# A change to a kernel

A Trainium2 kernel in raw Bass. Each change is traced through the code before it is run; then its result is given, and at the end why.

## The inputs

From the reference program:

~~~python
D_MODEL = 2048
BATCH = 1
SEQ = 256
DEPTH = 1
CONV_DIM = D_MODEL
CONV_WIDTH = 3
GDN_K_HEADS = 16
GDN_V_HEADS = 32
GDN_K_DIM = D_MODEL // GDN_K_HEADS
GDN_V_DIM = D_MODEL // GDN_V_HEADS
GDN_QK_WIDTH = GDN_K_HEADS * GDN_K_DIM
GDN_V_WIDTH = GDN_V_HEADS * GDN_V_DIM
GDN_CONV_WIDTH = 4
GDN_CHUNK = 64
FOX_HEADS = 16
FOX_DIM = D_MODEL // FOX_HEADS
FOX_WIDTH = FOX_HEADS * FOX_DIM
Q_BLOCK = 128
D_FF = 4 * D_MODEL
LN_EPS = 1e-5
NORM_EPS = 1e-6
DEEPNORM_ALPHA = (2 * DEPTH) ** 0.25
DEEPNORM_BETA = (8 * DEPTH) ** -0.25
SPLIT_SIZES = (CONV_DIM, CONV_DIM, CONV_DIM,
               GDN_QK_WIDTH, GDN_QK_WIDTH, GDN_V_WIDTH, GDN_V_WIDTH,
               GDN_V_HEADS, GDN_V_HEADS,
               FOX_WIDTH, FOX_WIDTH, FOX_WIDTH, FOX_HEADS,
               D_MODEL, D_MODEL, D_MODEL)
IN_WIDTH = sum(SPLIT_SIZES)
kernel_name = 'hybrid_conv_gdn_fox_gated_merge_deepnorm_adaln'
~~~

The reference program's inputs, by name, type and shape:

~~~text
x: float32 [1, 256, 2048]
c: float32 [1, 2048]
w_ada: float32 [1, 2048, 12288]
b_ada: float32 [1, 12288]
w_in: float32 [1, 2048, 26704]
conv_w: float32 [1, 3, 2048]
gdn_conv_w: float32 [1, 4, 6144]
gdn_a_log: float32 [1, 32]
gdn_dt_bias: float32 [1, 32]
gdn_norm_w: float32 [1, 64]
fox_f_bias: float32 [1, 16]
w_branch_a: float32 [1, 2048, 2048]
w_branch_b: float32 [1, 2048, 2048]
w_branch_c: float32 [1, 2048, 2048]
w_o: float32 [1, 2048, 2048]
ln1_g: float32 [1, 2048]
ln1_b: float32 [1, 2048]
w_ff1: float32 [1, 2048, 8192]
w_ff2: float32 [1, 8192, 2048]
ln2_g: float32 [1, 2048]
ln2_b: float32 [1, 2048]
~~~

## The kernel

This version passes the check below. Parts that the changes do not touch are left out, as marked.

~~~python
import concourse.bass as bass
from concourse import mybir
from contextlib import ExitStack
import math
F32 = mybir.dt.float32
F32R = mybir.dt.float32r
ALU = mybir.AluOpType
ACT = mybir.ActivationFunctionType
P = 128
S = 256
MT = S // P
D = 2048
KT = D // P
NC = 512
NCH = D // NC
BPC = NC // P
UK = 2
UPJ = KT // UK
RAWS = 4
# ... lines 20 to 23 left out
VH = 32
# ... lines 25 to 27 left out
VPC = NC // DV
QH = MT * VPC // KPC
BK = 16
NBK = P // BK
LEVELS = (4, 5)
TAPS_A, TAPS_G = 3, 4
LN_EPS, NORM_EPS = 1e-5, 1e-6
LOG_TERMS = 8
ALPHA = 2.0 ** 0.25
BIG = 1e30
NMOD = 6 * NCH
NMOD_FIRST = 2 * NCH
OFF_CB, OFF_CC, OFF_CH = 0, D, 2 * D
OFF_GQ, OFF_GK, OFF_GV, OFF_GZ = 3 * D, 4 * D, 5 * D, 6 * D
OFF_BA = 7 * D
OFF_FQ = 7 * D + 2 * VH
OFF_FK, OFF_FV, OFF_F = OFF_FQ + D, OFF_FQ + 2 * D, OFF_FQ + 3 * D
OFF_MA = OFF_F + FH
NSM = 2 * VH + FH
FIRST_GROUPS = 4
FIRST_W = UPJ // FIRST_GROUPS
MAIN_JOBS = (OFF_GQ, OFF_GK, OFF_GV, OFF_GZ, OFF_FQ, OFF_FK, OFF_FV, OFF_CC, OFF_CH, OFF_CB)
J_GQ, J_GK, J_GV, J_GZ, J_FQ, J_FK, J_FV, J_CC, J_CH, J_CB = range(10)
MAIN_UNITS = len(MAIN_JOBS) * UPJ
# ... lines 52 to 58 stand in the diff
MERGE_COLUMNS = MERGE_STEP * UPJ * UK
R_MAIN = NMOD_FIRST * UPJ
R_MERGE = R_MAIN + NCH * MAIN_RAW
R_OUT = R_MERGE + MERGE_UNITS + MMODS * UPJ
R_FF = R_OUT + NCH * UPJ
J_MERGE = NCH * len(MAIN_JOBS)
J_OUT = J_MERGE + 3 * NCH * 2
J_FF = J_OUT + NCH
FFQ = DFF // D
FF_JOBS = 2 * NCH
MOD_BANK = (0, 3)
AT_LAST, AT_SSQ, AT_GV, AT_KK, AT_LOW = 2, 46, 52, (56, 59), 62
AT_TOK, AT_BLOCKS, AT_MOD0, AT_INVERSE, AT_FQ = 67, 67, 70, 75, 82
AT_W, AT_D = (86, 91), (88, 93)
AT_Y, AT_Z, AT_X, AT_O = (95, 102), (96, 103), (98, 105), (99, 106)
AT_KS, AT_FK = 100, 108
# ... lines 75 to 81 stand in the diff
        for m in range(UPJ):
            if half == 0 and g and m == UPJ // 2:
                for u in range(FIRST_W):
                    yield "w", FIRST_W * (g - 1) + u, 0
            yield "m", n, m
    for u in range(FIRST_W):
        yield "w", FIRST_W * (FIRST_GROUPS - 1) + u, 0
# ... lines 89 to 94 stand in the diff
    return MOD_AFTER.index(u) if u in MOD_AFTER else None
def raw_place(u):
    return u + sum(mod_after(v) is not None for v in range(min(u, MAIN_UNITS)))
def merge_mod_after(u):
    if u == LEAD:
        return 0
    return u // MERGE_STEP if LEAD < u < MERGE_UNITS and u % MERGE_STEP == MERGE_STEP - 1 else None
def merge_place(u):
    return u + sum(merge_mod_after(v) is not None for v in range(u))
def plain_place(u):
    return u
class Signal:
    def __init__(self, sem, per):
        self.sem, self.per, self.made = sem, per, 0
    def value(self, i, k):
        return i * self.per + k
class Order:
    def __init__(self, eng, sem):
        self.eng, self.sem, self.base, self.i, self.pad, self.n, self.last = eng, sem, 0, 0, 0, 0, None
    def begin(self, i, pad):
        self.i, self.pad, self.n, self.last = i, pad, 0, None
    def do(self, ins, sig=None, k=None):
        if sig is None:
# ... lines 118 to 127 left out
    def after(self):
        if self.last is not None:
            self.eng.wait_ge(self.last[0], self.last[1])
            self.last = None
# ... lines 132 to 140 left out
def layer_program(nc, x, c, w_ada, b_ada, w_in, conv_w, gdn_conv_w, gdn_a_log, gdn_dt_bias,
# ... lines 142 to 144 left out
    with ctx:
# ... lines 146 to 156 left out
        raw = sb("raw", [P, RAWS, UK, NC])
# ... lines 158 to 203 left out
        c_act = sb("c_act", [P, KT])
# ... lines 205 to 209 left out
        heads = sb("heads", [P, 5, MT, VH])
# ... lines 211 to 260 left out
        bank = [ctx.enter_context(nc.psum_tensor(f"bank{p}", [P, NC], F32)) for p in range(4)]
        def signal(name, per=1):
            return Signal(ctx.enter_context(nc.semaphore(name)), per)
        raw_ready = [signal(f"raw_ready{s}") for s in range(RAWS)]
# ... lines 265 to 269 left out
        c_in, x_in, p_in, g_in, ws_in, ln_in, stored, slots_granted, beta_out, beta_in, decay_out = (
            signal(n) for n in ("c_in", "x_in", "p_in", "g_in", "ws_in", "ln_in", "stored", "slots_granted",
                                "beta_out", "beta_in", "decay_out"))
# ... lines 273 to 275 left out
        N = {}
        for name, per in dict(
                ident_made=1, masks_made=1, c_turned_in=1, c_made=1, x_turned=1, x_copied=1, rows_turned=1, rows_in=1,
                macc_first=1, mcol_first=1, mod_first=1, raw_summed=1, row_in=1, u_even=1, u_odd=1,
                u_hi_made=1, u_lo_made=1, small_done=1, small_in=1, small_neg=1, small_exp=1, small_sp=1, logs_made=1,
                beta_made=1, beta_turned=1, sums_done=1, sums_in=1, decay_left=1, heads_made=1, ln_var=1, ln_rstd=1, out_made=1,
# ... lines 282 to 309 left out
            for other in met:
                if other != me:
                    eng.wait_ge(met[other].sem, n)
        def second_halves(t, l):
            return t.rearrange("p q (b h c) -> p q b h c", h=2, c=1 << l)[:, :, :, 1, :]
        def change(h, l):
            return bank[h][:, 0:QH * P // 2].rearrange("p (q b c) -> p q b c", q=QH, c=1 << l)
        def r_cols(at, r):
            return slice(at + r * DV, at + (r + 1) * DV)
        def head(h):
            return slice(h * P, (h + 1) * P)
        def u2(g, which):
            t = u2_ring[:, g % U2, :]
            return t.rearrange("p (a b) -> p a b", a=2) if which == 2 else t[:, which * S:(which + 1) * S]
        def job_wait(eng, j):
            eng.wait_ge(units_used.sem, j * UPJ + (PARTS + UPJ))
        @block.sync
        def _(sp):
            def load(r, rl, src, k0, col):
                if not isinstance(col, int):
                    col = sp.snap(col)
                if not isinstance(k0, int):
                    k0 = sp.snap(k0)
# ... lines 333 to 340 stand in the diff
            def load_beta(h, t):
                if h == t == 0:
                    sp.wait_ge(beta_out.sem, 16)
                src = beta_d[t, :, :].rearrange("(i h r) (b c) -> h r b i c", i=NCH, r=2, c=BK)[h]
                src = src.rearrange("r b i c -> (r b) i c")
                at = (h * MT + t) * 2 * NBK
                sp.dma_start(beta_b[at:at + 2 * NBK, :, :], src).then_inc(beta_in.sem, 16)
            for r, (kind, n, m) in enumerate(FIRST):
                if kind == "m":
                    load(r, r, w_ada_t, UK * m, first_chunk(n) * NC)
                else:
                    load(r, r, w_in_t, UK * n, MAIN_JOBS[0])
            for i in range(NCH):
                r = 0
                if i == 0:
                    for m in FIRST_MODS:
                        load(R_MAIN + UPJ + m, UPJ + m, w_ada_t, UK * m, NMOD_FIRST * NC)
                    r = UPJ + len(FIRST_MODS)
                for u in range(UPJ if i == 0 else 0, MAIN_UNITS):
                    load(i * MAIN_RAW + (R_MAIN + r), r, w_in_t, UK * (u % UPJ), i * NC + MAIN_JOBS[u // UPJ])
                    r += 1
                    if i == 0 and u >= BETA_UNIT and u < BETA_UNIT + KPC * MT:
                        load_beta(*divmod(u - BETA_UNIT, MT))
# ... lines 364 to 369 left out
            for g in range(MERGES):
                b, i = divmod(g, NCH)
# ... lines 372 to 379 left out
            with sp.Fori(0, NCH // 2) as i:
                for u in range(2 * UPJ):
                    load(i * (2 * UPJ) + (R_OUT + u), u, w_o_t, UK * (u % UPJ), i * (2 * NC) + u // UPJ * NC)
            with sp.Fori(0, FFQ) as q:
# ... lines 384 to 392 left out
            for m in range(MT):
                sp.wait_ge(N["out_made"].sem, m + 1)
                sp.dma_start(out[0, m * P:(m + 1) * P, :], x1[:, m, :]).then_inc(stored.sem, 16)
            sp.wait_ge(stored.sem, 16 * MT)
# ... lines 397 to 463 left out
        def _(act):
            o = Order(act, own["act"])
            a = nc.scalar
            def activate(dst, src, func, name=None, k=None, **kw):
                o.do(a.activation(dst, src, func, **kw), N[name] if name else None, k)
            def hi_unit(n, u, r, rl):
                act.wait_ge(raw_ready[rl % RAWS].sem, r)
                act.wait_ge(units_used.sem, n + 1)
                a.activation(w_hi[:, u % PARTS, :, :], raw[:, rl % RAWS, :, :], ACT.Copy).then_inc(hi_ready.sem, 1)
            def slots(i, units, unit0, raws, raw0, place, count):
                def one():
                    s = count[0]
                    count[0] += 1
                    if s % 2 and s // 2 < units:
                        u = s // 2 + LEAD
                        rl = place(u)
                        hi_unit(i * units + (unit0 + u), u, i * (16 * raws // RAWS) + 16 * ((raw0 + rl) // RAWS + 1), rl)
                def go_on(times=1):
                    for _ in range(times):
                        one()
                return go_on
            act.dma_start(rows[0:KT, 4, :], c[0].rearrange("(r p) -> r p", p=P)).then_inc(c_in.sem, 16)
            o.begin(0, 80)
            act.wait_ge(N["c_turned_in"].sem, 1)
            activate(c_act[:, :], bank[1][:, 0:KT], ACT.Silu, "c_made", 1)
            act.dma_start(x_sb[:, :, :], x[0].rearrange("(m p) n -> p m n", p=P)).then_inc(x_in.sem, 16)
            act.dma_start(rows[0:6 * KT, 0, :], b_ada[0].rearrange("(r p) -> r p", p=P)).then_inc(p_in.sem, 16)
            for n, src in enumerate((ln1_g, ln1_b)):
                act.dma_start(rows[KT * (n + 1):KT * (n + 2), 4, :], src[0].rearrange("(r p) -> r p", p=P)).then_inc(p_in.sem, 16)
            taps_rows = gdn_conv_w[0].rearrange("w (r p) -> (w r) p", p=P)
            for h in range(2):
                act.dma_start(rows[0:96, 1 + h, :], taps_rows[96 * h:96 * h + 96, :]).then_inc(p_in.sem, 16)
            act.dma_start(rows[0:TAPS_A * KT, 3, :], conv_w[0].rearrange("w (r p) -> (w r) p", p=P)).then_inc(p_in.sem, 16)
            for at, n, src in ((0, VH, gdn_a_log), (VH, VH, gdn_dt_bias), (2 * VH, FH, fox_f_bias)):
                act.dma_start(gpar[:, at:at + n], src[0].partition_broadcast(P)).then_inc(g_in.sem, 16)
            act.dma_start(norm_w[:, :], gdn_norm_w[0].partition_broadcast(P)).then_inc(g_in.sem, 16)
# ... lines 500 to 506 stand in the diff
            row_copy(0)
            for n in range(4):
                act.wait_ge(N["x_turned"].sem, n + 1)
                activate(uT[:, 2 * n:2 * n + 2, :].rearrange("p a b -> p (a b)"), bank[2 + n % 2][:, :], ACT.Copy, "x_copied", n + 1)
            act.wait_ge(N["rows_turned"].sem, 1)
            activate(bada[:, :], bank[0][:, 0:96], ACT.Copy)
            activate(flat(cwg), bank[0][:, 96:288], ACT.Copy)
            activate(flat(cwa), bank[0][:, 288:336], ACT.Copy)
            activate(flat(lnc), bank[0][:, 336 + KT:336 + 3 * KT], ACT.Copy)
            o.after()
            act.sem_inc(N["rows_in"].sem, 1)
            for n in range(4, 8):
                act.wait_ge(N["x_turned"].sem, n + 1)
                activate(uT[:, 2 * n:2 * n + 2, :].rearrange("p a b -> p (a b)"), bank[2 + n % 2][:, :], ACT.Copy, "x_copied", n + 1)
            act.wait_ge(g_in.sem, 16 * 4)
            activate(gpar[:, 0:VH], gpar[:, 0:VH], ACT.Exp)
            o.after()
            row_copy(1)
            for group in range(FIRST_GROUPS):
                act.wait_ge(N["mod_first"].sem, group + 1)
                for g in (2 * group, 2 * group + 1):
                    k = 2 * g
                    activate(uT[:, k, :], uT[:, k, :], ACT.Identity, "u_even", g + 1,
# ... lines 530 to 534 left out
                for u in range(FIRST_W * group, FIRST_W * (group + 1)):
                    r = FIRST_AT["w", u, 0]
                    hi_unit(u, u, 16 * (r // RAWS + 1), r)
# ... lines 538 to 541 left out
            for i in range(NCH):
# ... lines 543 to 547 left out
                def to(slot):
                    while count[0] < slot:
                        next_slot()
# ... lines 551 to 566 left out
                def load_decay():
                    for t in range(MT):
                        src = decay_d[t, i * VPC:(i + 1) * VPC, :].rearrange("(h r) c -> h (r c)", r=2)
                        act.dma_start(IT[:, :, 2 * t:2 * t + 2, :].rearrange("p h r c -> p h (r c)"),
                                      src.partition_broadcast(P)).then_inc(decay_in.sem, 16)
                if i:
                    act.wait_ge(N["yc_done"].sem, i)
                    load_decay()
# ... lines 575 to 584 left out
                to(KT + 2)
                tap_copies(0, QC)
                if i == 0:
                    act.wait_ge(N["small_neg"].sem, 1)
                    activate(flat(sm), flat(sm), ACT.Exp, "small_exp", 1)
                to(2 * KT)
                wait("turned", 1)
                take_job(i, J_GK, stage[:, :, :])
                to(2 * KT + 2)
                tap_copies(1, KC)
                if i == 0:
                    to(AT_SUMS - 1)
                    act.wait_ge(N["small_sp"].sem, 1)
                    activate(heads[:, 2, :, :], sm2[:, :, 0:VH], ACT.Exp, "beta_made", 1, scale=-1.0)
                    to(AT_SUMS + 1)
                    act.wait_ge(N["beta_turned"].sem, 1)
                    activate(beta_T[0:VH, :, :], bank[0][0:VH, 0:MT * P].rearrange("p (m c) -> p m c", m=MT), ACT.Copy, scale=-1.0)
                    act.wait_ge(N["sums_done"].sem, 1)
                    decay_sums = bank[1][:, 0:MT * VH].rearrange("p (m h) -> p m h", m=MT)
                    activate(heads[:, 0, :, :], decay_sums, ACT.Copy)
                    activate(heads[:, 1, :, :], decay_sums, ACT.Exp)
                    activate(decay_T[0:VH, :, :], bank[1][0:VH, P:3 * P].rearrange("p (m c) -> p m c", m=MT), ACT.Copy)
                    activate(flat(fcum), bank[1][:, 3 * P:3 * P + MT * FH], ACT.Copy, "sums_in", 1)
# ... lines 608 to 619 stand in the diff
                o.after()
# ... lines 621 to 626 stand in the diff
                    activate(norm_tmp[n], bank[n][:, :], ACT.Ln, bias=eps_b[:, 0:1])
                next_slot()
                o.after()
# ... lines 630 to 635 stand in the diff
                def decays(n):
# ... lines 637 to 645 stand in the diff
                for b in range(NBK):
                    bs = slice(b * BK, (b + 1) * BK)
                    act.dma_start(low_d[:, b, :, :].rearrange("q s c -> s q c"),
                                  KB[bs, :, :, bs].rearrange("s h q c -> s (h q) c")).then_inc(low_out.sem, 16)
                to(AT_LOW + 3)
                silu(2, VC)
                to(AT_BLOCKS - 1)
                act.wait_ge(low_out.sem, low_out.value(i, 16 * NBK))
                act.dma_start(blocks, low_d[:, :, :, :].rearrange("q b s c -> (q b) s c")).then_inc(low_in.sem, 16)
                take_job(i, J_GZ, SZ[:, :, :], ACT.Silu)
                to(AT_TOK + 1)
                wait("tok_done", 1)
                for m in range(MT):
                    activate(ktok[:, m, :], bank[m][:, :], ACT.Copy, *(("k_tok_in", 1) if m else ()))
                wait("tok_done", 2)
                for m in range(MT):
                    activate(vtok[:, m, :], bank[2 + m][:, :], ACT.Copy, *(("v_tok_in", 1) if m else ()))
                to(AT_INVERSE)
                wait("inv_made", 1)
                act.dma_start(inverse_d[:, :, :, :].rearrange("q b s c -> (q b) s c"), inverse).then_inc(inv_out.sem, 16)
                to(AT_INVERSE + 4)
                act.wait_ge(inv_out.sem, inv_out.value(i, 16))
                wait("tt_zero", 1)
# ... lines 669 to 708 left out
                activate(rms[:, :], rms[:, :], ACT.Exp, "rms_out", 1, scale=-0.5)
# ... lines 710 to 713 left out
                for f in range(KPC):
                    for t in range(MT):
                        s_ = SC[:, f, t * P:(1 + 2 * t) * P]
                        activate(s_, s_, ACT.Exp, bias=fmax[:, 0, MT * f + t:MT * f + t + 1],
# ... lines 718 to 797 left out
            def ln_scale(which):
# ... lines 799 to 801 left out
                activate(rstd[:, :], rstd[:, :], ACT.Exp, "ln_rstd", which + 1, scale=-0.5)
# ... lines 803 to 855 left out
        def _(dve):
# ... lines 857 to 862 left out
            def stt(dst, in0, scalar, in1, op0, op1, name=None, k=None):
                o.do(v.scalar_tensor_tensor(dst, in0, scalar, in1, op0, op1), N[name] if name else None, k)
            def copy(dst, src, name=None, k=None):
                o.do(v.tensor_copy(dst, src), N[name] if name else None, k)
            def lo_unit(n, u, rl):
                dve.wait_ge(hi_ready.sem, n + 1)
                dve.wait_ge(units_used.sem, n + 1)
                v.tensor_tensor(w_lo[:, u % PARTS, :, :], raw[:, rl % RAWS, :, :], w_hi[:, u % PARTS, :, :],
# ... lines 871 to 873 left out
            def mod_unit(m, r, rl, into):
                dve.wait_ge(raw_ready[rl % RAWS].sem, r)
                for q in range(UK):
                    k = UK * m + q
                    src = raw[:, rl % RAWS, q, :]
                    o.after()
                    if k == 0:
                        ts(into, src, c_act[:, 0:1], None, ALU.mult)
                    else:
                        stt(into, src, c_act[:, k:k + 1], into, ALU.mult, ALU.add)
                o.after()
                dve.sem_inc(raw_free.sem, 1)
            def slots(i, units, unit0, raws, raw0, place, count):
                def one():
                    s = count[0]
                    count[0] += 1
                    if s % 2 and s // 2 < units:
# ... lines 891 to 894 left out
                        if place is merge_place:
                            m = merge_mod_after(u)
                            if m is not None:
# ... lines 898 to 901 left out
                                mod_unit(m % UPJ, 16 * ((raw0 + rl) // RAWS + 1), rl, macc[:, n % 2, :])
                                if m % UPJ == UPJ - 1:
                                    dve.sem_inc(N["macc_full"].sem, 1)
                        elif m is not None:
                            n = m // UPJ
                            if m % UPJ == 0 and (i or n >= 2):
                                dve.wait_ge(N["mcol_done"].sem, N["mcol_done"].value(i, n - 1))
                            rl += 1
                            mod_unit(m % UPJ, i * (16 * raws // RAWS) + 16 * ((raw0 + rl) // RAWS + 1), rl, macc[:, n % 2, :])
                            if m % UPJ == UPJ - 1:
                                dve.sem_inc(N["macc_ready"].sem, 1)
                def go_on(times=1):
                    for _ in range(times):
                        one()
                return go_on
            dve.sem_inc(raw_free.sem, RAWS)
            o.begin(0, 200)
            dve.wait_ge(N["c_made"].sem, 1)
            def first_unit(n, m):
                r = FIRST_AT["m", n, m]
                into, k = macc[:, n % 2, :], UK * m
                src = raw[:, r % RAWS, 0, :]
                dve.wait_ge(raw_ready[r % RAWS].sem, 16 * (r // RAWS + 1))
                if m == 0:
                    if n >= 2:
                        dve.wait_ge(N["mcol_first"].sem, n - 1)
# ... lines 928 to 933 stand in the diff
                    dve.sem_inc(N["macc_first"].sem, 1)
            def first_u(group):
                dve.wait_ge(N["mcol_first"].sem, 2 * group + 2)
                dve.wait_ge(N["rows_in"].sem, 1)
                k = BPC * group
                b = bank[1 - group % 2]
                tt(mod[:, k:k + BPC], b[:, KT:KT + BPC], bada[:, k:k + BPC], ALU.add)
                stt(mod[:, KT + k:KT + k + BPC], b[:, KT + BPC:KT + 2 * BPC], 1.0, bada[:, KT + k:KT + k + BPC], ALU.add, ALU.add)
                o.after()
                dve.sem_inc(N["mod_first"].sem, 1)
                dve.wait_ge(N["x_copied"].sem, 2 * group + 2)
                for g in (2 * group, 2 * group + 1):
                    k = 2 * g + 1
                    ts(uT[:, k, :], uT[:, k, :], mod[:, KT + k:KT + k + 1], mod[:, k:k + 1], ALU.mult, ALU.add, name="u_odd", k=g + 1)
            def first_lo(group):
                for g in (2 * group, 2 * group + 1):
                    dve.wait_ge(N["u_hi_made"].sem, g + 1)
                    tt(u_lo[:, 2 * g:2 * g + 2, :], uT[:, 2 * g:2 * g + 2, :], u_hi[:, 2 * g:2 * g + 2, :], ALU.subtract, "u_lo_made", g + 1)
# ... lines 952 to 959 stand in the diff
                        first_lo(FIRST_GROUPS - 1)
                    lo_unit(n, n, FIRST_AT[kind, n, m])
            o.end()
            def both(t):
                return t.unsqueeze(1).broadcast_to([P, MT, t.shape[1]])
            for i in range(NCH):
                o.begin(i, 400)
                count = [0 if i else UK * (UPJ - LEAD)]
                next_slot = slots(i, MAIN_UNITS, 0, MAIN_RAW, R_MAIN, raw_place, count)
                def wait(name, k):
                    dve.wait_ge(N[name].sem, N[name].value(i, k))
                def small_logs():
                    dve.wait_ge(N["small_exp"].sem, 1)
                    ts(flat(log_s), flat(sm), 2.0, None, ALU.add)
                    o.after()
                    o.do(v.reciprocal(flat(log_s), flat(log_s)))
                    o.after()
                    tt(flat(log_s), flat(log_s), flat(sm), ALU.mult)
                    o.after()
                    tt(flat(log_s2), flat(log_s), flat(log_s), ALU.mult)
                    o.after()
                    ts(flat(sm), flat(log_s2), 1.0 / (2 * LOG_TERMS + 1), None, ALU.mult)
# ... lines 982 to 988 stand in the diff
                    o.after()
                    ts(flat(sm), flat(sm), 2.0, None, ALU.mult)
                    o.after()
                    stt(flat(sm2), flat(sm2), 0.0, flat(sm), ALU.max, ALU.add, "small_sp", 1)
                    o.after()
                    stt(sm2[:, :, VH:2 * VH], sm2[:, :, VH:2 * VH], -1.0, both(gpar[:, 0:VH]), ALU.mult, ALU.mult)
                    ts(sm2[:, :, 2 * VH:NSM], sm2[:, :, 2 * VH:NSM], -1.0, None, ALU.mult)
                    o.after()
                    dve.sem_inc(N["logs_made"].sem, 1)
                def small_sums():
                    dve.wait_ge(N["sums_in"].sem, 1)
                    stt(heads[:, 3, :, :], heads[:, 2, :, :], -1.0, heads[:, 1, :, :], ALU.mult, ALU.mult)
                    tt(heads[:, 4, :, :], bank[1][:, MT * VH:2 * MT * VH].rearrange("p (m h) -> p m h", m=MT), heads[:, 0, :, :],
                       ALU.subtract, "decay_left", 1)
                    o.after()
                def small_start():
                    dve.wait_ge(N["small_in"].sem, 1)
                    dve.wait_ge(g_in.sem, 16 * 4)
                    ts(sm2[:, :, 0:VH], sm[:, :, 0:VH], -1.0, None, ALU.mult)
                    tt(sm2[:, :, VH:2 * VH], sm[:, :, VH:2 * VH], both(gpar[:, VH:2 * VH]), ALU.add)
                    stt(sm2[:, :, 2 * VH:NSM], sm[:, :, 2 * VH:NSM], -1.0, both(gpar[:, 2 * VH:2 * VH + FH]), ALU.mult, ALU.subtract)
                    o.after()
                    ts(flat(sm), flat(sm2), -1.0, None, ALU.mult)
                    o.after()
                    tt(flat(sm), flat(sm), flat(sm2), ALU.min, "small_neg", 1)
                def taps(dst, srcs, w, ntap, sig_name, sig_k, between=0, first=0):
                    for n in range(first, ntap):
                        o.after()
                        for b in range(BPC):
# ... lines 1018 to 1022 left out
                            else:
                                stt(dst[:, b, n:S], srcs(b)[:, 0:S - n], w(b, tap), dst[:, b, n:S], ALU.mult, ALU.add, *args)
                        next_slot(between)
                def mod_columns(n):
                    wait("mcol_done", n + 1)
                    at = i * (MODS * BPC) + (NMOD_FIRST + n) * BPC
                    tt(mod[:, bass.ds(at, BPC)], bank[MOD_BANK[n]][:, 0:BPC], bada[:, bass.ds(at, BPC)], ALU.add, "mod_made", n + 1)
# ... lines 1030 to 1037 left out
                def to(slot):
                    while count[0] < slot:
                        next_slot()
# ... lines 1041 to 1043 left out
                else:
                    for m in FIRST_MODS:
                        mod_unit(m, 16 * ((R_MAIN + UPJ + m) // RAWS + 1), UPJ + m, macc[:, 0, :])
# ... lines 1047 to 1051 left out
                def take_heads():
                    dve.wait_ge(N["heads_made"].sem, 1)
                    copy(cur[:, :, :, :].rearrange("p a m h -> p (a m) h"),
                         heads[:, :, :, :].rearrange("p a m h -> p (a m) h")[:, :, bass.ds(i * VPC, VPC)])
# ... lines 1056 to 1058 left out
                    take_heads()
                def over_heads(h, lo):
                    a = bank[2 + h % 2][:, lo:lo + MT * P].rearrange("p (t c) -> p t c", t=MT)
                    return a.unsqueeze(2).broadcast_to([P, MT, 2, P])
                def over_q(t, h):
                    return t[:, h, :, :].rearrange("p (t r) c -> p t r c", r=2)
                def low(h):
                    wait("kk_done", h + 1)
                    wait("decay_made", h + 1)
                    tt(over_q(KB, h), over_heads(h, 0), over_q(IT, h), ALU.mult)
                    o.after()
                    tt(over_q(IT, h), over_heads(h, MT * P), over_q(IT, h), ALU.mult, "low_made", h + 1)
                def convolve(k, between):
                    wait("tap_made", k + 1)
                    taps((QC, KC, VC)[k], halves(2 * (k % 2)), lambda b, tap: cur_cwg[:, k, tap, b:b + 1], TAPS_G, "conv_made", k + 1,
                         between, 1)
                if i == 0:
                    to(AT_SMALL)
                    small_start()
                to(KT + 4)
                convolve(0, 1)
                if i == 0:
                    small_logs()
# ... lines 1082 to 1088 stand in the diff
                    next_slot()
                    for q in range(QH):
                        t, r = divmod(q, 2)
                        ts(IT[:, h, q, :], IT[:, h, q, :], cur[:, 0, t, 2 * h + r:2 * h + r + 1],
                           0.0, ALU.subtract, ALU.min, *(("d_made", h + 1) if q == QH - 1 else ()))
                to(AT_GV)
                wait("rn_made", 1)
                for n in range(4):
                    src = (QC, KC)[n // 2][:, 2 * (n % 2):2 * (n % 2) + 2, :].rearrange("p a b -> p (a b)")
                    tt(src, src, norm_tmp[n], ALU.mult, *(("qk_made", 1) if n == 3 else ()))
                for n in range(2):
                    to(AT_KK[n] + 1)
                    low(2 * n)
                    low(2 * n + 1)
                convolve(2, 0)
                to(AT_BLOCKS)
                dve.wait_ge(low_in.sem, low_in.value(i, 16))
                dve.wait_ge(beta_in.sem, 16 * KPC * MT)
                tt(blocks, blocks, beta_b[:, bass.ds(i, 1), :].broadcast_to([P, BK, BK]), ALU.mult)
                o.after()
                tt(inverse, blocks, strict[:, :, :], ALU.mult)
                o.after()
                tt(inverse, inverse, eye[:, :, :], ALU.add)
                for j in range(1, BK - 1):
# ... lines 1113 to 1117 left out
                    tt(inverse[:, 0:j, j + 1:BK], inverse[:, 0:j, j + 1:BK], outer[:, 0:j, j + 1:BK], ALU.add,
# ... lines 1119 to 1130 left out
                for n, l in enumerate(LEVELS):
                    to(AT_W[n] + 1)
                    for h in range(KPC):
                        wait("w_done", 4 * n + h + 1)
                        for q in range(QH):
                            t, r = divmod(q, 2)
                            stt(W[h][:, q, :], bank[h][:, q * P:(q + 1) * P], cur[:, 2, t, 2 * h + r:2 * h + r + 1],
                                level_mask[:, n, :], ALU.mult, ALU.mult, *(("w_made", 4 * n + h + 1) if q == QH - 1 else ()))
                    to(AT_D[n] + 1)
                    for h in range(KPC):
                        wait("d_done", 4 * n + h + 1)
                        dst = second_halves(TT[:, h, :, :], l)
                        tt(dst, dst, change(h, l), ALU.add, "tt_made", 4 * n + h + 1)
# ... lines 1144 to 1147 left out
                for t in range(MT):
                    to(AT_Z[t] + 1)
                    for h in range(KPC):
                        wait("z_done", 4 * t + h + 1)
                        for r in range(2):
                            dst = VB[h][low_rows, t, r, :]
                            stt(dst, bank[h][low_rows, r_cols(3 * P, r)], cur[low_rows, 2, t, 2 * h + r:2 * h + r + 1], dst,
                                ALU.mult, ALU.add, *(("r_made", 4 * t + h + 1) if r else ()))
                    if t == 0:
# ... lines 1157 to 1162 left out
                        for h in range(KPC):
                            wait("ks_done", h + 1)
                            for r in range(2):
                                dst = VB[h][:, 1, r, :]
                                stt(dst, bank[h][:, r_cols(3 * P, r)], cur[:, 3, 1, 2 * h + r:2 * h + r + 1], dst,
                                    ALU.mult, ALU.add, *(("r1_made", h + 1) if r else ()))
                to(AT_O[1] + 1)
                for h in range(KPC):
                    wait("qs_made", h + 1)
                    tt(vtok[:, 1, head(h)], O1[h], bank[h][:, P:2 * P], ALU.add, "o1_made", h + 1)
# ... lines 1173 to 1176 left out
                for m in range(MT):
                    wait("osq_made", m + 1)
                    o.do(v.tensor_reduce(rms[:, m * VPC:(m + 1) * VPC], osq[m].rearrange("p (h d) -> p h d", d=DV),
                                         mybir.AxisListType.X, ALU.add), *((N["rms_in"], 1) if m else ()))
                wait("cum_done", 1)
                for f in range(KPC):
                    ck = bank[f // 2][:, (f % 2) * S:(f % 2 + 1) * S]
                    stt(BI[:, f, 0:P], ck[:, 0:P], cur_f[:, 0, f:f + 1], causal_big[:, :], ALU.subtract, ALU.add)
                    ts(BI[:, f, P:2 * P], ck[:, 0:P], cur_f[:, 1, f:f + 1], None, ALU.subtract)
                    stt(BI[:, f, 2 * P:3 * P], ck[:, P:2 * P], cur_f[:, 1, f:f + 1], causal_big[:, :], ALU.subtract, ALU.add,
# ... lines 1187 to 1194 left out
                for f in range(KPC):
                    stt(SC[:, f, :], bank[f][:, 0:3 * P], float(P) ** -0.5, BI[:, f, :], ALU.mult, ALU.subtract,
# ... lines 1197 to 1232 left out
            def merge_to(slot):
                while count[0] < slot:
                    next_slot()
                    n, at = divmod(count[0] - 6, MERGE_COLUMNS)
                    if at == 0 and 0 < n <= MMODS or count[0] == MERGE_UNITS * UK:
# ... lines 1238 to 1240 left out
                        tt(mod[:, k:k + BPC], bank[n % 4][:, 0:BPC], bada[:, k:k + BPC], ALU.add, "mod_full", n + 1)
            for b in range(3):
# ... lines 1243 to 1245 left out
                for i in range(NCH):
# ... lines 1247 to 1252 left out
                    if b:
                        o.do_count(v.tensor_tensor(gated[:, :, :], sig[:, :, :], acc[1][:, :, :], ALU.mult), acc_free[1].sem, j // 2 + 2)
                        o.after()
                        o.do_count(v.tensor_tensor(mg, mg, gated[:, :, :], ALU.add), N["merged_made"].sem, g + 1)
# ... lines 1257 to 1268 left out
            ts(scale2, scale2, 1.0, None, ALU.add)
# ... lines 1270 to 1272 left out
            tt(lnc[:, 1, :], lnc[:, 1, :], mod[:, 3 * KT:4 * KT], ALU.add)
# ... lines 1274 to 1278 left out
            with dve.Fori(0, NCH // 2) as i:
# ... lines 1280 to 1282 left out
                for j in range(2):
# ... lines 1284 to 1290 left out
                    stt(xr[:, :, cols], x1[:, :, cols], ALPHA, xr[:, :, cols], ALU.mult, ALU.add)
# ... lines 1292 to 1309 left out
            for i in range(FFQ):
# ... lines 1311 to 1314 left out
                if i == 0:
                    for g in range(KT // 2):
# ... lines 1317 to 1320 left out
                        ts(u2(g, 1), bank[k % 4][:, 0:S], lnc[:, 0, k:k + 1], lnc[:, 1, k:k + 1], ALU.mult, ALU.add, name="u2_odd", k=g + 1)
# ... lines 1322 to 1327 left out
                    for n in range(2 * NCH):
# ... lines 1329 to 1333 left out
                        else:
                            tt(xr[:, :, cols], xr[:, :, cols], ln_b[:, cols].unsqueeze(1).broadcast_to([P, MT, NC]), ALU.add,
# ... lines 1336 to 1347 left out
                for j in range(NCH, FF_JOBS):
# ... lines 1349 to 1357 left out
                    tt(xr[:, :, cols], xr[:, :, cols], ff_part[:, :, :], ALU.add)
# ... lines 1359 to 1365 left out
            for m in range(MT):
                stt(xr[:, m, :], xr[:, m, :], aggr[:, m, 0:1], ln_g[:, :], ALU.subtract, ALU.mult)
                o.after()
                stt(x1[:, m, :], xr[:, m, :], rstd[:, m:m + 1], ln_b[:, :], ALU.mult, ALU.add, "out_made", m + 1)
            o.after()
        @block.tensor
        def _(pe):
# ... lines 1373 to 1425 left out
            def first_unit(n, m):
                r = FIRST_AT["m", n, m]
                k = UK * m + 1
                pe.wait_ge(raw_ready[r % RAWS].sem, 16 * (r // RAWS + 1))
                if n >= 2 and m == 0:
                    pe.wait_ge(N["row_in"].sem, n - 1)
                mm(acc[1][0:1, n % 2, :], c_act[:, k:k + 1], raw[:, r % RAWS, 1, :], m == 0, m == UPJ - 1).then_inc(N["raw_summed"].sem, 1)
# ... lines 1433 to 1436 left out
                if n % 2 == 0 and n >= 4:
                    pe.wait_ge(N["mod_first"].sem, n // 2 - 1)
                for b in range(BPC):
                    col = bank[1 - n // 2 % 2][:, at + b:at + b + 1]
                    mm(col, macc[:, n % 2, b * P:(b + 1) * P], ones[:, 0:1], True, False)
                    last = mm(col, row_sb[0:1, n % 2, b * P:(b + 1) * P], ones[0:1, 0:1], False, True)
                last.then_inc(N["mcol_first"].sem, 1)
            first_count = [0]
            first_slot = slots(0, MAIN_UNITS, 0, first_count, lambda job, s: (u_hi, u_lo))
            def first_job(group):
                if group == 0:
                    pe.wait_ge(ws_in.sem, 32)
                for g in (2 * group, 2 * group + 1):
                    for k in (2 * g, 2 * g + 1):
                        pe.wait_ge(N["u_odd" if k % 2 else "u_even"].sem, g + 1)
                        for m in range(MT):
                            last = mm(bank[2 + m][:, 0:NSM], uT[:, k, m * P:(m + 1) * P], ws[:, k, :], k == 0, k == KT - 1)
                    if g == KT // 2 - 1:
                        last.then_inc(N["small_done"].sem, 1)
                    pe.wait_ge(N["u_lo_made"].sem, g + 1)
                    first_slot(UK)
            pe.wait_ge(N["masks_made"].sem, 1)
            pe.wait_ge(N["c_made"].sem, 1)
# ... lines 1460 to 1466 stand in the diff
                            turn_rows()
                    if n and m == 1:
                        if n == 3:
                            pe.wait_ge(N["rows_in"].sem, 1)
                        first_columns(n - 1)
                    if n % 2 == 0 and group and m == 5:
                        first_job(group - 1)
            first_columns(NMOD_FIRST - 1)
            first_job(FIRST_GROUPS - 1)
            def small_sums():
                pe.wait_ge(N["logs_made"].sem, 1)
                pe.wait_ge(N["beta_made"].sem, 1)
                for m in range(MT):
                    last = turn(bank[0][0:VH, m * P:(m + 1) * P], heads[:, 2, m, :])
                last.then_inc(N["beta_turned"].sem, 1)
                for m in range(MT):
                    mm(bank[1][:, m * VH:(m + 1) * VH], upper[:, :], sm2[:, m, VH:2 * VH])
                    mm(bank[1][:, (MT + m) * VH:(MT + m + 1) * VH], ones[:, :], sm2[:, m, VH:2 * VH])
                    mm(bank[1][0:VH, (1 + m) * P:(2 + m) * P], sm2[:, m, VH:2 * VH], upper[:, :])
                at = 3 * P
                mm(bank[1][:, at:at + FH], upper[:, :], sm2[:, 0, 2 * VH:NSM])
                mm(bank[1][:, at + FH:at + 2 * FH], ones[:, :], sm2[:, 0, 2 * VH:NSM], True, False)
                mm(bank[1][:, at + FH:at + 2 * FH], upper[:, :], sm2[:, 1, 2 * VH:NSM], False, True).then_inc(N["sums_done"].sem, 1)
            for i in range(NCH):
# ... lines 1491 to 1507 left out
                def to(slot):
                    assert count[0] <= slot, (count[0], slot)
                    next_slot(slot - count[0])
                def turn_last(i):
                    wait_taken(i, J_CB)
                    pe.wait_ge(N["mod_made"].sem, N["mod_made"].value(i, MODS))
                    turn_stage(0, "c_turned", 3)
                if i:
                    to(AT_LAST)
                    turn_last(i - 1)
                to(KT + 2)
                wait_taken(i, J_GQ)
                if i:
                    pe.wait_ge(N["ya_made"].sem, i)
                turn_stage(0, "turned", 1)
                to(2 * KT + 2)
                wait_taken(i, J_GK)
                if i:
                    pe.wait_ge(N["ch_made"].sem, i)
                turn_stage(2, "turned", 2)
                if i == 0:
                    to(AT_SUMS)
                    wait("conv_made", 1)
                    small_sums()
                to(AT_SSQ)
                wait("sq_made", 1)
                wait("conv_made", 2)
                for n in range(4):
                    last = mm(bank[n][:, :], ones[:, :], norm_tmp[n])
                last.then_inc(N["ssq_done"].sem, 1)
                to(AT_GV)
                wait_taken(i, J_GV)
                wait("rn_made", 1)
                turn_stage(0, "turned", 3)
                to(AT_KK[0])
                wait("qk_made", 1)
                for n in range(2):
                    to(AT_KK[n])
                    for h in (2 * n, 2 * n + 1):
                        if n:
                            wait("low_made", h - 1)
                        for t in range(MT):
                            ts_ = slice(t * P, (t + 1) * P)
                            mm(bank[2 + h % 2][:, t * P:(t + 1) * P], KC[:, h, ts_], KC[:, h, ts_])
                            last = mm(bank[2 + h % 2][:, (MT + t) * P:(MT + t + 1) * P], KC[:, h, ts_], QC[:, h, ts_])
                        last.then_inc(N["kk_done"].sem, 1)
                to(AT_TOK)
                wait("conv_made", 3)
                for b in range(BPC):
                    for m in range(MT):
                        last = turn(bank[m][:, b * P:(b + 1) * P], KC[:, b, m * P:(m + 1) * P])
                last.then_inc(N["tok_done"].sem, 1)
                wait("silu_made", 3)
                wait("low_made", KPC)
# ... lines 1562 to 1769 left out
def kernel(**inputs):
# ... lines 1771 to 1775 left out
    for name in _INPUTS:
        arrays[f"in_{name}"] = np.ascontiguousarray(inputs[name])
        args.append(nc.dram_tensor(f"in_{name}", arrays[f"in_{name}"].shape, F32, kind="ExternalInput").ap())
    out = nc.dram_tensor("out_dram", (1, S, D), F32, kind="ExternalOutput").ap()
    layer_program(nc, *args, out)
    return run_bass_kernel_spmd(nc, [arrays], core_ids=[0]).results[0]["out_dram"]
~~~

## The check

Each version is built for the chip and then run in the instruction-level simulator with its race detector on. The run must end, and the outputs must be finite and agree with the reference within bounds. A version can fail by a data race, a semaphore race, a deadlock, NaN or inf, wrong values, a read of memory that it has not written, or a refusal by the build. The simulator fills memory that was never written with NaN and refuses most reads of bytes that still belong to an earlier tile.

## Change 1, to the kernel above

~~~diff
--- before.py
+++ after.py
@@ -52,7 +52,7 @@
 MODS = 2
 MMODS = NMOD - NMOD_FIRST - MODS * NCH
 MAIN_RAW = MAIN_UNITS + MODS * UPJ
-MOD_AFTER = (5, 7, 9, 11, 13, 15, 18, 21, 45, 47, 49, 51, 53, 55, 57, 60)
+MOD_AFTER = (8, 9, 10, 11, 12, 19, 20, 21, 45, 47, 49, 51, 53, 55, 57, 60)
 MERGES = 3 * NCH
 MERGE_UNITS = MERGES * 2 * UPJ
 MERGE_STEP = MERGE_UNITS // (MMODS * UPJ)
@@ -75,7 +75,7 @@
 AT_SCORES, AT_YB, AT_PROB, AT_YC, AT_CC, AT_CH = 114, 122, 132, 136, 139, 146
 SLOTS = 2 * MAIN_UNITS
 BETA_UNIT = 24
-AT_SMALL, AT_SUMS = KT + 1, 36
+AT_SMALL, AT_SUMS, AT_DECAY = KT + 1, 40, 50
 def first_units():
     for n in range(NMOD_FIRST):
         g, half = divmod(n, 2)
@@ -89,6 +89,10 @@
 FIRST = tuple(first_units())
 FIRST_AT = {f: r for r, f in enumerate(FIRST)}
 FIRST_MODS = tuple(m for m in range(len(MOD_AFTER)) if MOD_AFTER[m] < UPJ)
+def on_pe(n, m):
+    return m != 3 if n % 2 or n == 0 else m in (0, 1, 6, 7)
+def pe_units(n, m):
+    return sum(on_pe(*divmod(v, UPJ)) for v in range(n * UPJ + m + 1))
 def first_chunk(n):
     return n // 2 + n % 2 * NCH
 def mod_after(u):
@@ -333,8 +337,8 @@
                 sp.wait_ge(raw_free.sem, r + 1)
                 if isinstance(r, int) and RAWS <= r < len(FIRST) + RAWS:
                     kind, n, m = FIRST[r - RAWS]
-                    if kind == "m":
-                        sp.wait_ge(N["raw_summed"].sem, n * UPJ + m + 1)
+                    if kind == "m" and on_pe(n, m):
+                        sp.wait_ge(N["raw_summed"].sem, pe_units(n, m))
                 sp.sem_inc(slots_granted.sem, 1)
                 sp.dma_start(raw[:, rl % RAWS, :, :], src[:, bass.ds(k0, UK), bass.ds(col, NC)]
                              ).then_inc(raw_ready[rl % RAWS].sem, 16)
@@ -500,7 +504,7 @@
             act.dma_start(ws[:, :, 0:2 * VH], w_in_t[:, :, OFF_BA:OFF_BA + 2 * VH]).then_inc(ws_in.sem, 16)
             act.dma_start(ws[:, :, 2 * VH:NSM], w_in_t[:, :, OFF_F:OFF_F + FH]).then_inc(ws_in.sem, 16)
             def row_copy(n):
-                act.wait_ge(N["raw_summed"].sem, (n + 1) * UPJ)
+                act.wait_ge(N["raw_summed"].sem, pe_units(n, UPJ - 1))
                 if n >= 2:
                     act.wait_ge(N["mcol_first"].sem, n - 1)
                 activate(row_sb[0:1, n % 2, :], acc[1][0:1, n % 2, :], ACT.Copy, "row_in", n + 1)
@@ -608,12 +612,6 @@
                     o.after()
                     act.dma_start(beta_d[:, :, :].rearrange("m h c -> h m c"), beta_T[0:VH, :, :]).then_inc(beta_out.sem, 16)
                     act.dma_start(decay_d[:, :, :].rearrange("m h c -> h m c"), decay_T[0:VH, :, :]).then_inc(decay_out.sem, 16)
-                    next_slot()
-                    act.wait_ge(N["decay_left"].sem, 1)
-                    activate(heads[:, 4, :, :], heads[:, 4, :, :], ACT.Exp, "heads_made", 1)
-                    next_slot()
-                    act.wait_ge(decay_out.sem, 16)
-                    load_decay()
                 to(AT_SSQ - 4)
                 silu(0, QC)
                 silu(1, KC)
@@ -621,6 +619,9 @@
                 for n in range(4):
                     src = (QC, KC)[n // 2][:, 2 * (n % 2):2 * (n % 2) + 2, :]
                     activate(norm_tmp[n], src.rearrange("p a b -> p (a b)"), ACT.Square, *(("sq_made", 1) if n == 3 else ()))
+                if i == 0:
+                    act.wait_ge(N["decay_left"].sem, 1)
+                    activate(heads[:, 4, :, :], heads[:, 4, :, :], ACT.Exp, "heads_made", 1)
                 to(AT_SSQ + 1)
                 wait("ssq_done", 1)
                 for n in range(4):
@@ -630,6 +631,9 @@
                 for n in range(4):
                     kw = dict(bias=eps_b[:, 1:2]) if n < 2 else {}
                     activate(norm_tmp[n], norm_tmp[n], ACT.Exp, *(("rn_made", 1) if n == 3 else ()), scale=-0.5, **kw)
+                if i == 0:
+                    act.wait_ge(decay_out.sem, 16)
+                    load_decay()
                 to(3 * KT)
                 wait("turned", 2)
                 take_job(i, J_GV, stage[:, :, :])
@@ -637,9 +641,13 @@
                     for h in (2 * n, 2 * n + 1):
                         wait("d_made", h + 1)
                         activate(IT[:, h, :, :], IT[:, h, :, :], ACT.Exp, "decay_made", h + 1)
-                decays(0)
+                if i:
+                    decays(0)
                 to(AT_GV + 1)
                 tap_copies(2, VC)
+                if i == 0:
+                    to(AT_DECAY + 4)
+                    decays(0)
                 decays(1)
                 to(AT_LOW)
                 wait("low_made", KPC)
@@ -928,6 +936,9 @@
                     ts(into, src, c_act[:, k:k + 1], None, ALU.mult)
                 else:
                     stt(into, src, c_act[:, k:k + 1], into, ALU.mult, ALU.add)
+                if not on_pe(n, m):
+                    o.after()
+                    stt(into, raw[:, r % RAWS, 1, :], c_act[:, k + 1:k + 2], into, ALU.mult, ALU.add)
                 o.after()
                 dve.sem_inc(raw_free.sem, 1)
                 if m == UPJ - 1:
@@ -952,8 +963,8 @@
             for kind, n, m in FIRST:
                 if kind == "m":
                     first_unit(n, m)
-                    if n and n % 2 == 0 and m < 2:
-                        (first_u, first_lo)[m](n // 2 - 1)
+                    if n and n % 2 == 0 and m in (2, 3):
+                        (first_u, first_lo)[m - 2](n // 2 - 1)
                 else:
                     if n == UPJ - FIRST_W:
                         first_u(FIRST_GROUPS - 1)
@@ -982,7 +993,7 @@
                     for n in range(LOG_TERMS - 1, 0, -1):
                         o.after()
                         stt(flat(sm), flat(sm), 1.0 / (2 * n + 1), flat(log_s2), ALU.add, ALU.mult)
-                        if n % 4 == 0:
+                        if n % 2 == 0:
                             next_slot()
                     o.after()
                     stt(flat(sm), flat(sm), 1.0, flat(log_s), ALU.add, ALU.mult)
@@ -1082,7 +1093,9 @@
                 to(2 * KT + 4)
                 convolve(1, 1)
                 if i == 0:
+                    to(AT_SUMS + 2)
                     small_sums()
+                    to(AT_DECAY)
                     take_heads()
                 dve.wait_ge(decay_in.sem, decay_in.value(i, 16 * MT))
                 for h in range(KPC):
@@ -1460,7 +1473,8 @@
             for n in range(NMOD_FIRST):
                 group = n // 2
                 for m in range(UPJ):
-                    first_unit(n, m)
+                    if on_pe(n, m):
+                        first_unit(n, m)
                     if n == 1:
                         turn_x(m)
                         if m == 3:
~~~

### Trace

1. The hunks, in order.
- `MOD_AFTER` moves the first eight streamed mod units to after units 8-12 and 19-21. `FIRST_MODS` follows from it.
- `AT_SUMS` goes from 36 to 40, and `AT_DECAY = 50` is new.
- `on_pe` and `pe_units` are new, and the sync wait on `raw_summed` and `row_copy` use them.
- ACT, i == 0: the `decay_left` wait, the Exp of `heads[4]` and `load_decay()` leave the place before `silu`. They go to after the squares and after the norm Exp. `decays(0)` goes after slot 54.
- DVE: `first_unit` gains a second-row `stt`, `first_u`/`first_lo` move to m = 2, 3, `small_logs` has more slots, `small_sums` runs at `to(AT_SUMS + 2)` and `take_heads` at `to(AT_DECAY)`.
- PE: `first_unit` runs only where `on_pe` holds.

2. `MOD_AFTER`. UPJ = 8. The smallest entry is 8, so `FIRST_MODS = ()` and sync starts at r = 8. `raw_place(8)` = 8 + 0 = 8 and `raw_place(9)` = 10, in step with unit 8, mod 0, unit 9. There are still 16 entries, and units 21 and 60 still end the two halves. Mod 0 now writes `macc[:, 0, :]` at unit 8. `first_u(3)` on DVE waited for `mcol_first` 8, which covers PE's reads of both macc halves. This hunk is sound. The sync lines that issue the later mod loads are left out.

3. Can the tighter raw ring stall? Where mods follow units u-2 and u-1, the load of u reuses the slot of u-2, so ACT may lead DVE by at most two units. LEAD is not printed, but `merge_mod_after` bounds it. MERGE_STEP = 192 // 64 = 3. LEAD = 1 would return index 0 at both u = 1 and u = 2, and LEAD = 5 would lose index 1. The pattern is one-to-one for LEAD 2 to 4. At `to(34)` ACT has reached unit 16+LEAD, while DVE, waiting at count 36, has finished 17+LEAD. That gives no cycle.

4. First units. For n = 0 or odd, PE takes seven units (all but m = 3). For n = 2, 4, 6 it takes m = 0, 1, 6, 7. Both sets keep m = 0 (start) and m = 7 (stop). `pe_units(0,7)` = 7, `pe_units(1,7)` = 14, `pe_units(2,7)` = 18, matching PE's increments. A unit not on PE has both rows read by DVE, then `o.after()` and `sem_inc(raw_free)`, so its slot is released after both reads. The new `stt` reads `into` after an `o.after()`, and `c_act` column k+1 is at most 15. Raw and macc are SBUF tensors, legal for VectorE.

5. Does moving `first_u` to m = 2 lock anything? For n = 2 it waits for `mcol_first` 2, which PE makes in `first_columns(1)` at m = 1. ACT's hi units wait for `mod_first`, and the w units are loaded before m = 4, after `first_lo` at m = 3. PE needs them at m = 5. The order is acyclic.

6. `AT_SUMS = 40` against sync, which stops after unit 24 for `beta_out`. ACT's `to(41)` needs hi units up to 19+LEAD, at most 23, already loaded. DVE's `to(42)` needs at most unit 24. `small_sp` comes at DVE count 26, before ACT waits at 39. It closes.

7. The block removed from ACT carried the wait `decay_left`. What did it protect? PE's `small_sums` puts decay totals in `bank[1]` columns 64-127. DVE reads them: `tt(heads[:, 4, :, :], bank[1][:, MT * VH:2 * MT * VH]..., "decay_left", 1)`. At AT_SSQ = 46 PE writes every bank in full: `mm(bank[n][:, :], ones[:, :], norm_tmp[n])`, after `wait("sq_made", 1)` and `wait("conv_made", 2)`. Before the change, ACT waited for `decay_left` ahead of the squares, so `sq_made` carried the DVE read with it. Now `sq_made` is incremented by the fourth Square, and `act.wait_ge(N["decay_left"].sem, 1)` stands after it. That path is gone.

8. Does `conv_made` 2 replace it? DVE issues `convolve(1, 1)`, then `to(AT_SUMS + 2)`, then `small_sums()`. `conv_made` 2 precedes the bank read. ACT's squares need the convolved QC and KC and nothing from `small_sums`. No order there.

9. Do the slots replace it? To be at 46, PE has run slots 0-45, units up to 22. DVE at count 42 has run slots 0-41, and slot 41 makes unit 41//2 + LEAD = 20+LEAD, at least 22. So every lo unit that PE needs exists before `small_sums` starts. ACT at count 42 has likewise made hi unit 22 before `sq_made`. A LEAD of 1 would have forced an order through unit 23's predecessor, but step 3 rules it out. Any slots inside the unprinted `silu` add only hi units and do not wait for `decay_left`.

10. `sums_in` orders ACT's own reads of bank 1 before the squares, but DVE only starts its read after `sums_in`. DVE's read and PE's new write of `bank[1]` are therefore unordered, on the same bank, quadrants and columns. The Trainium skill's PSUM page says the hardware does not arbitrate between a TensorE write and a VectorE read of one bank and quadrant, and that such access must be guarded by semaphore. In time DVE would usually read first, since silu and the squares take a while, but nothing enforces it.

11. Remaining places. `take_heads` waits for `heads_made`, made by ACT before `to(47)`, while DVE waits at 50. `load_decay` waits for `decay_out`. `d_made` 1-4 come at DVE counts 51-54, and ACT's moved `decays(0)` waits after `to(54)`. PE at 52 needs units up to 25 and DVE has 24+LEAD, so no deadlock is seen. `small_logs` with three slots takes DVE from 23 to 26, below the next `to(36)`.

12. The first-unit split and the slot moves hold. The one fault is the lost edge from DVE's `bank[1]` read to PE's sum-of-squares write at slot 46 of i = 0. A detector that works from ordering should report it, so a data race is forecast. The residual doubt lies in PE's unprinted slot code.

Verdict before the run: it fails with a data race (chance of passing: 14 in 100).

### Result

The version failed with a data race.

~~~text
PsumBankConflict: PSUM bank conflict (core 0): PE WRITE(bank1) and the earlier DVE READ(bank1) both use PSUM bank 5, partitions 0-31, and nothing orders them: the earlier instruction is DVE instruction #197 and engine PE is only synchronized with DVE instructions through #194.
Prior Instruction I-7512 : DVE TensorTensor out=[dt.float32@heads_86_set+256:[[320, 128], [1, 64]]] in=[dt.float32@bank1_set+64:[[512, 128], [1, 64]], dt.float32@heads_86_set:[[320, 128], [1, 64]]] op=AluOpType.subtract  update:S[decay_left]++1
Current Instruction I-14663 :  PE Matmult out=[dt.float32@bank1_set:[[512, 128], [1, 512]]] in=[dt.float32@KB_62_set+512:[[2048, 128], [1, 512]], dt.float32@ones_73_set:[[128, 128], [1, 128]]] start_tensor_calc=True stop_tensor_calc=True tile_size=(128, 128) tile_position=(0, 0) 
~~~

## Trying a fix

Steps 7 to 10 found it. DVE #197, I-7512, is the `decay_left` subtraction reading `bank1` from column 64. PE's I-14663 is the `norm_tmp[1]` sum of squares, synchronized only through DVE #194. PE needs a `decay_left` wait before slot 46's matmuls.

~~~diff
--- before.py
+++ after.py
@@ -1547,4 +1547,6 @@
                 wait("sq_made", 1)
                 wait("conv_made", 2)
+                if i == 0:
+                    pe.wait_ge(N["decay_left"].sem, 1)
                 for n in range(4):
                     last = mm(bank[n][:, :], ones[:, :], norm_tmp[n])
~~~

The subtraction itself raises `decay_left`, so the wait orders its bank read before PE's write and leaves ACT's later Exp where the change put it. DVE reaches `small_sums` at count 42 after PE's `sums_done` at slot 40 and needs nothing from PE's slot 46, so no cycle is seen. The remaining risk is a second fault hidden behind this one, in `load_decay` or `decays(0)`, where left-out buffers or slot code matter. Chance of passing: 86 in 100.

The patched version passed the check.

The run confirms that the `decay_left` wait on PE cures the race, and the feared second fault in `load_decay` or `decays(0)` did not show; the patched version was not run on a chip. The printed code also orders DVE's read after `sums_done`, through its `sums_in` wait; the read still needs nothing from PE's slot 46. The change stays whole. In chunk 0 the `bank[0]` matmul now waits too, though only `bank[1]` needs it. ACT's wait ahead of the fourth Square was another possible place, untried.

## Why change 1 failed

The deciding rule is in the Trainium skill's PSUM page: two engines on one bank and quadrant need a semaphore between them, since the chip does not arbitrate. Before the change, ACT's `decay_left` wait ahead of its Squares let `sq_made` carry the DVE read to PE. On silicon an overlap raises `PSUM_COLLISION` and can corrupt the read, and a late read would take squares' sums. How often the timing overlaps on a chip was not run.

The trace in hindsight. The forecast of a data race was right. Step 7 decided it, by listing what the moved `decay_left` wait had carried into `sq_made`. Steps 8 and 9 closed the other paths: `conv_made` 2 comes before the read, and the units that PE needs by slot 46 exist before DVE reaches `small_sums`, for LEAD 2 to 4. Step 9 rested on PE's unprinted slot code and on a LEAD bounded in step 3 from `merge_mod_after`; the message settles that doubt. Step 3 is loose in one place: `lo_unit` waits for `hi_ready`, so DVE cannot have finished unit 17+LEAD while ACT has made only unit 16+LEAD; the verdict does not rest on it. The patched version passed the simulator with one wait added, so the doubts about deadlock over `AT_DECAY` and the raw ring did not show in it.

To carry over. When a wait is moved past the instruction that increments a semaphore for a third engine, list what that semaphore carried transitively, and check that the engine which next overwrites those bytes, or next accesses that PSUM bank and quadrant, is still ordered after the other engine's last access, directly or through another semaphore.
